# A change to a kernel

A Trainium2 kernel in raw Bass. Each change is traced through the code before it is run; then its result is given, and at the end why.

## The inputs

From the reference program:

~~~python
D_MODEL = 1024
BATCH = 1
SEQ = 2048
DEPTH = 2
GRID_W = 64
CTX_LEN = 256
HEAD_DIM = 64
ROPE_BASE = 10000.0
LN_EPS = 1e-5
A_HEADS = D_MODEL // 256
A_KV_HEADS = A_HEADS // 2
A_GROUP = A_HEADS // A_KV_HEADS
A_WIDTH = A_HEADS * HEAD_DIM
A_KV_WIDTH = A_KV_HEADS * HEAD_DIM
WINDOW = 128
B_HEADS = 3 * D_MODEL // 512
B_QK_DIM = 32
B_V_DIM = 2 * B_QK_DIM
B_QK_WIDTH = B_HEADS * 2 * B_QK_DIM
B_WIDTH = B_HEADS * B_V_DIM
Q_BLOCK = 128
C_HEADS = 3 * D_MODEL // 512
C_WIDTH = C_HEADS * HEAD_DIM
C_GATE_WIDTH = 2 * 2 * C_HEADS
CHUNK = 64
D_MIX = A_WIDTH + B_WIDTH + C_WIDTH
D_IN = 2 * A_WIDTH + 2 * A_KV_WIDTH + 2 * B_QK_WIDTH + 2 * B_WIDTH + 5 * C_WIDTH + C_GATE_WIDTH
ALPHA = (2 * DEPTH) ** 0.25
BETA = (8 * DEPTH) ** -0.25
kernel_name = "hymba_style_diffusion_hybrid_block"
_drawn_inputs = setup_inputs
def setup_inputs(seed: int = 0) -> dict:
    key = jax.random.key(seed)
    ks = jax.random.split(key, 16)
    def nrm(k, shape, s):
        return jax.random.normal(k, shape, jnp.float32) * s
    return {
        "x": nrm(ks[0], (BATCH, SEQ, D_MODEL), 1.0),
        "c": nrm(ks[1], (BATCH, D_MODEL), 1.0),
        "ctx": nrm(ks[2], (BATCH, CTX_LEN, D_MODEL), 1.0),
        "c_ctx": nrm(ks[3], (D_MODEL,), 1.0),
        "w_mod": nrm(ks[4], (DEPTH, D_MODEL, 3 * D_MODEL), 0.5 * D_MODEL ** -0.5),
        "b_mod": nrm(ks[5], (DEPTH, 3 * D_MODEL), 0.02),
        "w_in": nrm(ks[6], (DEPTH, D_MODEL, D_IN), D_MODEL ** -0.5),
        "attn_sink": nrm(ks[7], (DEPTH, A_HEADS), 0.5),
        "diff_lambda": nrm(ks[8], (DEPTH, 4, B_QK_DIM), 0.1),
        "diff_norm_g": 1.0 + nrm(ks[9], (DEPTH, B_V_DIM), 0.02),
        "mlstm_i_bias": nrm(ks[10], (DEPTH, 2, C_HEADS), 0.1),
        "mlstm_f_bias": jnp.linspace(3.0, 6.0, C_HEADS, dtype=jnp.float32) + nrm(ks[11], (DEPTH, 2, C_HEADS), 0.1),
        "mlstm_norm_g": 1.0 + nrm(ks[12], (DEPTH, C_WIDTH), 0.02),
        "w_out": nrm(ks[13], (DEPTH, D_MIX, D_MODEL), BETA * D_MIX ** -0.5),
        "ln_g": 1.0 + nrm(ks[14], (DEPTH, D_MODEL), 0.02),
        "ln_b": nrm(ks[15], (DEPTH, D_MODEL), 0.02),
    }
def setup_inputs(seed=0):
    import zlib
    import numpy as np
    out = dict(_drawn_inputs(seed))
    spreads = {}
    factors = {'ctx': 8.0,
     'c_ctx': 5.493,
     'b_mod': 8.0,
     'attn_sink': 64.0,
     'diff_lambda': 8.0,
     'diff_norm_g': 49.661,
     'mlstm_i_bias': 64.0,
     'mlstm_f_bias': 2.951,
     'mlstm_norm_g': 64.0}
    for name, (base, spread) in spreads.items():
        noise = np.random.default_rng([zlib.crc32(name.encode()), seed]).standard_normal(out[name].shape)
        drawn = base * np.exp(spread * noise) if base else spread * noise
        out[name] = jnp.asarray(drawn.astype(out[name].dtype))
    for name, factor in factors.items():
        out[name] = (out[name] * factor).astype(out[name].dtype)
    return out
~~~

## The kernel

This version passes the check below. Parts that the changes do not touch are left out, as marked.

~~~python
from contextlib import ExitStack
import numpy as np
import concourse.bass as bass
from concourse import mybir
F32 = mybir.dt.float32
BF16 = mybir.dt.bfloat16
ALU = mybir.AluOpType
ACT = mybir.ActivationFunctionType
AX = mybir.AxisListType
P = 128
DM = 1024
KT = DM // P
# ... lines 13 to 17 left out
HD = 64
A_HEADS, A_KV = 4, 2
B_HEADS, B_QK = 6, 32
C_HEADS = 6
# ... lines 22 to 59 left out
def modulation(k, l, names):
    nc, io, d, ps = k.nc, k.io, k.d, k.ps
    with ExitStack() as st:
# ... lines 63 to 67 left out
        w_ld, b_ld, done, added, stored, cols_ld = names["w_ld"], names["b_ld"], names["done"], names["added"], names["stored"], names["cols_ld"]
# ... lines 69 to 103 left out
def natural_project(k, l, hT, s):
    nc, io, d, ps = k.nc, k.io, k.d, k.ps
    with ExitStack() as st:
        sb = k.buffers(st)
        wn = sb("wn", [P, NCH, KT, CW])
        xt = sb("xt", [P, 2, DM])
# ... lines 110 to 113 left out
        w_ld, x_ld, n_st = s["w_ld"], s["x_ld"], s["n_st"]
        turned, h_ready, kept = s["turned"], s["h_ready"], s["kept"]
        prod, evac, v_free, z_free, n_ready = s["prod"], s["evac"], s["v_free"], s["z_free"], s["n_ready"]
# ... lines 117 to 179 left out
        def _(dve):
# ... lines 181 to 190 left out
            def gates(i, u):
# ... lines 192 to 200 left out
                nc.vector.tensor_tensor(nt[:, u, SC:NW], nt[:, u, SC:NW], sz[:, u, :], ALU.mult).then_inc(n_ready, 1)
# ... lines 202 to 217 left out
        def _(act):
            act.sem_inc(v_free, 3)
            def body(i, u):
                base = 12 * i + (6 * u + HEAD)
                act.wait_ge(n_st[u], 32 * i + 16)
                def chunk(c):
                    act.wait_ge(prod, base + (c + 1))
                chunk(0)
                nc.scalar.copy(nt[:, u, VA:SA], ps[:, 2, 0:P])
                nc.scalar.activation(nt[:, u, SA:VB], ps[:, 2, P:CW], ACT.Sigmoid).then_inc(evac, 1)
                chunk(1)
                nc.scalar.copy(nt[:, u, VB:SB], ps[:, 3, 0:CW]).then_inc(v_free, 1)
                chunk(2)
                nc.scalar.activation(nt[:, u, SB:VM], ps[:, 4, 0:CW], ACT.Sigmoid).then_inc(evac, 1)
                chunk(3)
                nc.scalar.copy(nt[:, u, VM:SC], ps[:, 5, 0:CW]).then_inc(v_free, 1)
                chunk(4)
                nc.scalar.activation(nt[:, u, SC:NW], ps[:, 6, 0:CW], ACT.Sigmoid).then_inc(v_free, 1)
                chunk(5)
                nc.scalar.activation(sz[:, u, :], ps[:, 7, 0:CW], ACT.Sigmoid).then_inc(evac, 1)
# ... lines 238 to 241 left out
        def _(pool):
            pool.sem_inc(kept, 2)
            with pool.Fori(0, PAIRS) as i:
                for u in range(2):
                    pool.wait_ge(h_ready, 2 * i + (u + 1))
                    nc.gpsimd.tensor_copy(hT[:, :, bass.ds(i * (2 * P) + u * P, P)], hs[:, u, :, :]).then_inc(kept, 1)
def transposed_project(k, l, hT, s, kinds, first, pairs, out):
# ... lines 249 to 252 left out
    NB = len(TB)
    R = sum(rope) * 4
    with ExitStack() as st:
# ... lines 256 to 264 left out
        w_ld, tab_ld, o_st, prod, evac, rot, rot_free, done, chain = (
            s["w_ld"], s["tab_ld"], s["o_st"], s["prod"], s["evac"], s["rot"], s["rot_free"], s["done"], s["chain"])
        which = 1 if split else 0
        blocks = [(u, b) for u in range(2) for b in range(NB)]
        @block.sync
        def _(sp):
            for u in range(2):
                sp.sem_inc(o_st[u], 16 * parts)
                sp.dma_start(wt[:, u, :, :], io["w_tr"][l, first + u, :, :, :]).then_inc(w_ld[u], 16)
# ... lines 274 to 276 left out
            def store(i, n, u, b):
                sp.wait_ge(done, 2 * NB * i + (n + 3))
                t0, w = TB[b]
                for dst, src in out(i, u, b, t0, w, ob[:, n % 2, :, 0:w]):
                    sp.dma_start(dst, src).then_inc(o_st[n % 2], 16)
            def turn(i, more):
                for n, (u, b) in enumerate(blocks):
                    store(i, n, u, b)
                    if b == NB - 1 and more:
                        sp.wait_ge(prod, 2 * NB * i + NB * (u + 1))
                        sp.dma_start(wt[:, u, :, :], io["w_tr"][l, bass.ds(2 * i + (first + 2 + u), 1), :, :, :]
                                     .rearrange("o p k n -> p (o k) n")).then_inc(w_ld[u], 16)
# ... lines 289 to 292 left out
            for u in range(2):
                sp.wait_ge(o_st[u], 16 * parts * (1 + NB * pairs))
# ... lines 295 to 301 left out
        def _(pe):
            if R:
                pe.wait_ge(tab_ld, 32)
            def body(i):
                r = 0
                for n, (u, b) in enumerate(blocks):
                    if b == 0:
                        pe.wait_ge(w_ld[u], 16 * i + 16)
                    t0, w = TB[b]
                    pe.wait_ge(evac, 2 * NB * i + (n + 1))
                    for j in range(KT):
                        mm = nc.tensor.matmul(ps[:, b, 0:w], wt[:, u, j, :], hT[:, j, t0:t0 + w],
                                              start=(j == 0), stop=(j == KT - 1))
                    mm.then_inc(prod, 1)
                    if rope[u] and b >= 1:
                        pe.wait_ge(evac, 2 * NB * i + (n + NB))
                        pe.wait_ge(rot_free, R * i + (r + 1))
                        nc.tensor.matmul(ps[:, 5 + r % 2, 0:512], perm[:], qs[:, (n - 1) % 2, 0:512],
                                         start=True, stop=True).then_inc(rot, 1)
                        r += 1
            loop(pe, body)
        @block.scalar
        def _(act):
            act.sem_inc(evac, NB)
            def body(i):
                for n, (u, b) in enumerate(blocks):
                    w = TB[b][1]
                    act.wait_ge(prod, 2 * NB * i + (n + 1))
                    act.wait_ge(done, 2 * NB * i + (n + 1))
                    nc.scalar.copy(qs[:, n % 2, 0:w], ps[:, b, 0:w]).then_inc(evac, 1)
            loop(act, body)
        @block.vector
        def _(dve):
            link = Chain(dve, chain)
            steps = 3 * 2 * NB + R
            dve.sem_inc(rot_free, 2)
            dve.sem_inc(done, 2)
            if R:
                dve.wait_ge(tab_ld, 32)
            def body(i):
                link.turn(steps * i)
                r = 0
                for n, (u, b) in enumerate(blocks):
# ... lines 345 to 348 left out
                    dve.wait_ge(o_st[v], 16 * parts * NB * i + 16 * parts * (n // 2 + 1))
                    if rope[u] and b < 4:
                        nc.vector.tensor_tensor(t1[:, v, 0:w], src, tab[:, 0, t0:t0 + w], ALU.mult)
                        dve.wait_ge(rot, R * i + (r + 1))
                        nc.vector.tensor_tensor(t2[:, v, 0:w], ps[:, 5 + r % 2, 0:w], tab[:, 1, t0:t0 + w],
                                                ALU.mult).then_inc(rot_free, 1)
# ... lines 355 to 369 left out
                    last.then_inc(done, 1)
# ... lines 371 to 378 left out
def mlstm_gates(k, l, s, cols, knat, v1):
    nc, io, d, ps = k.nc, k.io, k.d, k.ps
    with ExitStack() as st:
# ... lines 382 to 391 left out
        staged, turned, kept = s["staged"], s["turned"], s["kept"]
        @block.sync
        def _(sp):
# ... lines 395 to 408 left out
            with sp.Fori(0, NT // 2 - 1) as i:
                for u in range(2):
                    sp.wait_ge(turned, 2 * i + (u + 3))
# ... lines 412 to 424 left out
        def _(dve):
# ... lines 426 to 461 left out
            with dve.Fori(0, NT // 2) as i:
                for u in range(2):
                    dve.wait_ge(turned, 2 * i + (u + 1))
                    nc.vector.tensor_copy(turn[:, u, :, :], stat[:, :, bass.ds(i * (2 * P) + u * P, P)]).then_inc(staged, 1)
        @block.scalar
        def _(act):
# ... lines 468 to 476 left out
            act.sem_inc(kept, 2)
            with act.Fori(0, NT // 2) as i:
                for u in range(2):
                    act.wait_ge(turned, 2 * i + (u + 3))
# ... lines 481 to 485 left out
        def _(pe):
            pe.sem_inc(turned, 2)
            with pe.Fori(0, NT // 2) as i:
                for u in range(2):
# ... lines 490 to 496 left out
                    tr.then_inc(turned, 1)
def mlstm_states(k, l, s, cols, knat, v1, states):
    nc, io, d, ps = k.nc, k.io, k.d, k.ps
    with ExitStack() as st:
# ... lines 501 to 504 left out
        d_ld, weighed, prod, stepped = s["d_ld"], s["weighed"], s["prod"], s["stepped"]
        head = [(NT - 2, NT - 1, NT - 1, NT - 2), (NT - 1, NT - 2, 0, NTL - 1)]
        def steps(eng, body):
# ... lines 508 to 520 left out
        def _(pool):
            nc.gpsimd.memset(states[:, NT // 2:NTL, :, :, :], 0.0).then_inc(s["cleared3"], 1)
            def body(n, u, f, b, fn, bn):
                pool.wait_ge(prod, n + 1)
                for way, c in ((0, f), (1, b)):
                    op = nc.gpsimd.tensor_tensor(
                        kw[:, u, way, :, :], knat[:, bass.ds(c, 1), :].rearrange("p o (h e) -> p (o h) e", e=HD),
                        cols[:, bass.ds(c, 1), UPDATE, way * C_HEADS:(way + 1) * C_HEADS].rearrange("p o h -> p (o h)")
                        .unsqueeze(2).to_broadcast([P, C_HEADS, HD]), ALU.mult)
                op.then_inc(weighed, 1)
            steps(pool, body)
        @block.tensor
        def _(pe):
            pe.sem_inc(prod, 2)
            def body(n, u, f, b, fn, bn):
                pe.wait_ge(weighed, n + 1)
                pe.wait_ge(stepped, n + 1)
                for way, c in ((0, f), (1, b)):
                    for p in range(PAIRS_C):
                        mm = nc.tensor.matmul(ps[:, 2 * u + way, p * PV:(p + 1) * PV],
                                              kw[:, u, way, 2 * p:2 * p + 2, :].rearrange("p h e -> p (h e)"),
                                              v1[:, bass.ds(c, 1), 2 * p:2 * p + 2, :].rearrange("p o h e -> p (o h e)"),
                                              start=True, stop=True)
                mm.then_inc(prod, 1)
            steps(pe, body)
        @block.vector
        def _(dve):
            dve.sem_inc(stepped, 1)
# ... lines 549 to 552 left out
            def body(n, u, f, b, fn, bn):
                dve.wait_ge(prod, n + 3)
                dve.wait_ge(stepped, n + 2)
                for way, c, cn in ((0, f, fn), (1, b, bn)):
                    for p in range(PAIRS_C):
                        for h in range(2):
                            half, at = slice(64 * h, 64 * h + 64), slice(h * SV, (h + 1) * SV)
                            state = lambda c: states[half, bass.ds(c, 1), way, p, at].rearrange("p o e -> p (o e)")
                            op = nc.vector.scalar_tensor_tensor(
                                out=state(cn), in0=state(c), scalar=dec[half, way, p, bass.ds(c, 1)],
                                in1=ps[half, 2 * u + way, p * PV + h * SV:p * PV + (h + 1) * SV],
                                op0=ALU.mult, op1=ALU.add)
                op.then_inc(stepped, 1)
            steps(dve, body)
def mlstm_outputs(k, l, s, cols, v1, states):
    nc, io, d, ps = k.nc, k.io, k.d, k.ps
    with ExitStack() as st:
# ... lines 570 to 580 left out
        yt = sb("yt", [P, 2, C_HEADS * HD])
        block = st.enter_context(nc.Block())
        (m_ld, c_ld, y_st, cleared, logits, gated, scored, mixed, intra, inter, inter_free, chain, ready, y_done) = (
            s[n] for n in ("m_ld", "c_ld", "y_st", "cleared2", "logits", "gated", "scored", "mixed", "intra", "inter",
                           "inter_free", "den_steps", "ready", "y_done"))
        LOADS = 5
        @block.sync
        def _(sp):
            sp.dma_start(mask[:], io["causal"]).then_inc(m_ld, 16)
            sp.wait_ge(cleared, 1)
            def load(c, u):
                span = bass.ds(c * P, P)
                pairs = lambda j: d["qkc"][j, :, span].rearrange("(c p) t -> p c t", p=P)
                sp.dma_start(kt[:, u, :, :], pairs(1)).then_inc(c_ld[u], 16)
                sp.dma_start(qt[:, u, :, :], pairs(0)).then_inc(c_ld[u], 16)
                for h in range(2):
                    half = slice(64 * h, 64 * h + 64)
                    sp.dma_start(qd[half, u, :, h, :], pairs(0)[half, :, :]).then_inc(c_ld[u], 16)
                sp.dma_start(ur[:, u, :, :], d["u"][:, span].partition_broadcast(P)).then_inc(c_ld[u], 16)
            def store(c, u):
                sp.wait_ge(y_done, c + (1 + 2))
                sp.dma_start(d["y"][bass.ds(c * P, P), 640:DM], yt[:, u, :]).then_inc(y_st[u], 16)
            for u in range(2):
                sp.sem_inc(y_st[u], 16)
# ... lines 605 to 623 left out
        def _(pe):
# ... lines 625 to 643 left out
            def first():
                score(0, 0, 0)
                incoming(0, 0)
                within(0, 0)
            def body(c, u, i, more):
                if more:
                    score(c + 1, 1 - u, i + u)
                    pe.wait_ge(inter_free, 2 * c + 2)
                    incoming(c + 1, 1 - u)
                    within(c + 1, 1 - u)
# ... lines 654 to 663 left out
        def _(dve):
# ... lines 665 to 675 left out
            def mix(c, u):
                dve.wait_ge(scored, c + 1)
                dve.wait_ge(gated, c + 1)
                for way in range(2):
                    span = slice(way * C_HEADS, (way + 1) * C_HEADS)
                    nc.vector.tensor_tensor(mt[:, span, :].rearrange("p n t -> p (n t)"),
                                            ps[:, 0:2, :].rearrange("p b t -> p (b t)")[:, 0:C_HEADS * P],
                                            gate[:, u, span, :].rearrange("p n t -> p (n t)"), ALU.mult).then_inc(mixed, 1)
            def finish(c, u):
# ... lines 685 to 688 left out
                for way in range(2):
                    lo = way * C_HEADS
                    nc.vector.tensor_tensor(
# ... lines 692 to 694 left out
                        .to_broadcast([P, PAIRS_C, 2, SV]), ALU.mult).then_inc(inter_free, 1)
# ... lines 696 to 707 left out
            def first():
                logit(0, 0, 0)
                mix(0, 0)
            def body(c, u, i, more):
                if more:
                    logit(c + 1, 1 - u, i + u)
                finish(c, u)
                if more:
                    mix(c + 1, 1 - u)
            over_chunks(dve, first, body)
        @block.gpsimd
        def _(pool):
            pool.sem_inc(y_done, 2)
# ... lines 721 to 737 left out
def window(k, l, s):
# ... lines 739 to 741 left out
    with ExitStack() as st:
# ... lines 743 to 755 left out
        yt = sb("yt", [P, 2, A_HEADS * HD])
        block = st.enter_context(nc.Block())
        c_ld, ld, y_st, cleared, scored, maxed, chain, weighed, turned, ev_a, ev_d, summed, o_out, back, y_done = (
# ... lines 759 to 773 left out
        def _(sp):
# ... lines 775 to 779 left out
            def load(n, u, local):
                for g in range(A_KV):
                    sp.dma_start(qt[64 * g:64 * g + 64, u, 2 * g:2 * g + 2, :],
                                 d["qa"][g, :, bass.ds(n * P, P)].rearrange("(h e) t -> e h t", e=HD)).then_inc(ld[u], 16)
                if local:
                    sp.dma_start(kw[:, u, :], d["ka"][:, bass.ds(n * P, 3 * WIN)]).then_inc(ld[u], 16)
                    sp.dma_start(vw[:, u, :, :], d["va"][bass.ds(n * P, 3 * WIN), :].rearrange("(c p) v -> p c v", p=P)
                                 ).then_inc(ld[u], 16)
            def store(n, u):
                sp.wait_ge(y_done, n + 1)
                sp.dma_start(d["y"][bass.ds(n * P, P), 0:A_HEADS * HD], yt[:, u, :]).then_inc(y_st[u], 16)
            for u in range(2):
                sp.sem_inc(y_st[u], 16)
                load(u, u, True)
            def turn(i, local):
                for u in range(2):
                    sp.wait_ge(summed, 4 * i + (2 * u + 4))
# ... lines 797 to 806 left out
        def _(pe):
            pe.sem_inc(summed, 2)
            pe.sem_inc(turned, 2)
# ... lines 810 to 822 left out
            def turn(n, g, nk, more=None):
# ... lines 824 to 826 left out
                for t in range(nk):
                    bank, at = banks(nk)[t]
                    if t == 4 and more is not None:
                        pe.wait_ge(y_done, more)
# ... lines 831 to 833 left out
                tr.then_inc(turned, 1)
            def values(n, u, g, nk):
# ... lines 836 to 843 left out
                mm.then_inc(summed, 1)
# ... lines 845 to 849 left out
            def body(n, u, i, nk, mask, before):
                pe.wait_ge(ld[u], 64 * i + (64 if nk == 5 else 32))
                score(n, u, 0, nk, mask)
                if before:
                    pnk = 2 if (nk == 2 and u == 1) else 5
                    turn(n - 1, 1, pnk)
                    values(n - 1, 1 - u, 1, pnk)
                score(n, u, 1, nk, mask)
                if before:
                    turn_back(n - 1)
                turn(n, 0, nk, n if before else None)
                values(n, u, 0, nk)
# ... lines 862 to 867 left out
        def _(act):
            act.sem_inc(ev_a, 1)
            act.sem_inc(weighed, 2)
            def weigh(n, u, h, nk):
                act.wait_ge(maxed, 4 * n + (h + 2))
                act.wait_ge(turned, 2 * n + (h // 2 + 1))
# ... lines 874 to 878 left out
            def move(n, g, nk):
                act.wait_ge(turned, 2 * n + (g + 3))
                act.wait_ge(summed, 2 * n + (g + 1))
# ... lines 882 to 886 left out
            def body(n, u, i, nk, mask, before):
                weigh(n, u, 0, nk)
                weigh(n, u, 1, nk)
                if before:
                    move(n - 1, 1, 2 if (nk == 2 and u == 1) else 5)
                weigh(n, u, 2, nk)
                weigh(n, u, 3, nk)
                move(n, 0, nk)
            blocks(act, body, lambda n, nk: move(n - 1, 1, nk))
        @block.vector
        def _(dve):
# ... lines 898 to 902 left out
            nc.vector.tensor_scalar(nsink[:], sink[:], -1.0, None, ALU.mult).then_inc(maxed, 1)
            dve.wait_ge(maxed, 1)
            dve.sem_inc(ev_d, 1)
            dve.sem_inc(o_out, 1)
            def most(n, u, h, nk):
# ... lines 908 to 910 left out
                nc.vector.tensor_scalar(nm[:, u, h:h + 1], mx[:, u, h:h + 1], -SCALE, nsink[:, h:h + 1],
                                        ALU.mult, ALU.min).then_inc(maxed, 1)
            def move(n, g, nk):
                dve.wait_ge(turned, 2 * n + (g + 3))
                dve.wait_ge(summed, 2 * n + (g + 1))
# ... lines 916 to 919 left out
            def take_sums(n):
                dve.wait_ge(summed, 2 * n + 4)
                dve.wait_ge(back, n) if not isinstance(n, int) or n > 0 else None
                nc.vector.tensor_copy(ot[:], ps[:, 7, 0:2 * P]).then_inc(o_out, 1)
            def finish(n, u, turn_of):
# ... lines 925 to 929 left out
                nc.vector.tensor_tensor(
# ... lines 931 to 933 left out
                    ALU.mult).then_inc(y_done, 1)
            def body(n, u, i, nk, mask, before):
                link.turn(6 * n - 2 if before else 0)
                most(n, u, 0, nk)
                most(n, u, 1, nk)
                if before:
                    move(n - 1, 1, 2 if (nk == 2 and u == 1) else 5)
                    take_sums(n - 1)
                most(n, u, 2, nk)
                most(n, u, 3, nk)
                if before:
                    finish(n - 1, 1 - u, 16 * i + 16 * u)
                move(n, 0, nk)
# ... lines 947 to 953 left out
GB = 2
# ... lines 955 to 962 left out
def stack_loads(sp, sem, d, dst_q, dst_k, h, m, q_span, k_span):
    rows = bass.ds(h * (2 * B_QK) + m * B_QK, B_QK)
# ... lines 965 to 971 left out
def lambdas(k, l, s, nlam):
    nc, io = k.nc, k.io
    with ExitStack() as st:
        sb = k.buffers(st)
        lv, pv, e, li = sb("lv", [P, 4, B_QK]), sb("pv", [P, 2, B_QK]), sb("e", [P, 2]), sb("li", [P, 1])
        ld, steps, exps = s["lam_ld"], s["lam_steps"], s["lam_exps"]
        block = st.enter_context(nc.Block())
        @block.sync
        def _(sp):
            sp.dma_start(lv[:], io["diff_lambda"][l, :, :].partition_broadcast(P)).then_inc(ld, 16)
            sp.dma_start(li[:], io["lam_init"][l, 0:1].partition_broadcast(P)).then_inc(ld, 16)
        @block.vector
        def _(dve):
            link = Chain(dve, steps)
            dve.wait_ge(ld, 32)
# ... lines 987 to 993 left out
        def _(act):
            act.wait_ge(steps, 2)
            nc.scalar.activation(e[:], e[:], ACT.Exp).then_inc(exps, 1)
def differential(k, l, s, nlam):
    nc, io, d, ps = k.nc, k.io, k.d, k.ps
    SCALE = B_QK ** -0.5
    with ExitStack() as st:
# ... lines 1001 to 1012 left out
        yt = sb("yt", [P, 2, GB, HD])
        block = st.enter_context(nc.Block())
        s_ld, v_ld, y_st = s["s_ld"], s["v_ld"], s["y_st"]
        v_ready, cleared, scored, maxed, chain, weighed, mixed, turned, ev_a, ev_d, half_summed, summed, o_out, back, y_done = (
# ... lines 1017 to 1043 left out
        def _(sp):
# ... lines 1045 to 1052 left out
            def store(h, w, g, slot):
                sp.wait_ge(y_done, w + 1)
                sp.dma_start(d["y"][bass.ds(g * GQ, GQ), bass.ds(h * HD + 256, HD)].rearrange("(b p) e -> p b e", p=P),
                             yt[:, slot, :, :]).then_inc(y_st[slot], 16)
            for slot in range(2):
                sp.sem_inc(y_st[slot], 16)
                values(0, slot)
            stacks(0, 0)
            for half in range(2):
                sp.wait_ge(v_ld[half], 16)
                sp.sem_inc(v_ready[half], NG)
            sp.wait_ge(s_ld, 16 * STACK_LOADS)
            stacks(1, 1)
            for h in range(B_HEADS):
                more = h + 1 < B_HEADS
# ... lines 1068 to 1074 left out
                if more:
                    sp.wait_ge(summed, NG * (h + 1))
                    values(h + 1, 1)
                    for half in range(2):
                        sp.wait_ge(v_ld[half], 16 * (h + 2))
                        sp.sem_inc(v_ready[half], NG)
# ... lines 1081 to 1087 left out
        def _(pe):
# ... lines 1089 to 1099 left out
            def turn(n, v, pieces):
                for j in pieces:
# ... lines 1102 to 1112 left out
                    tr.then_inc(turned, 1)
            def values(w, slot, part):
# ... lines 1115 to 1127 left out
                if part == 3:
                    mm.then_inc(summed, 1)
# ... lines 1130 to 1164 left out
        def _(act):
            act.sem_inc(weighed, EX)
            act.sem_inc(ev_a, 1)
            def weigh(n, v, m, old):
                act.wait_ge(maxed, 2 * n + (m + 1))
                for e, (lo, hi, banks) in enumerate(EXP_PARTS):
                    if m == 0 and e == EX - 1 and old:
                        act.wait_ge(turned, 5 * (n - 2) + 5)
                    nc.scalar.activation(pr[:, v, m, lo:hi], row[:, lo:hi], ACT.Exp, bias=nm[:, v, m:m + 1],
                                         scale=SCALE, accum_out=sums[:, v, m, e:e + 1]).then_inc(weighed, 1)
            def move(n, at, j):
                t0, nt = PIECES[j]
                act.wait_ge(turned, 5 * n + (j + 1))
                nc.scalar.copy(pt[:, at // 2, t0:t0 + nt, (at % 2) * P:(at % 2 + 1) * P],
                               ps[:, 5 + j % 2, 0:nt * P].rearrange("p (t q) -> p t q", q=P)).then_inc(ev_a, 1)
            def body(h, hs, g, w, at):
                for b in at.blocks:
                    n, v = UB * w + b, b % 2
                    old, last = at.block(b - 2), at.block(b - 1)
                    if old:
                        move(n - 2, (b - 2) % UB, 2)
                    if not at.tail:
                        weigh(n, v, 0, old)
                    if old:
                        move(n - 2, (b - 2) % UB, 3)
                    if last:
                        if b % 2 == 1 and at.group(b // 2 - 2):
                            act.wait_ge(summed, 2 * w + (b // 2 - 1))
                        move(n - 1, (b - 1) % UB, 0)
                    if not at.tail:
                        weigh(n, v, 1, old)
                    if last:
                        move(n - 1, (b - 1) % UB, 1)
            turns(act, body)
        @block.vector
        def _(dve):
            link = Chain(dve, chain)
            for counter in (ev_d, o_out, back):
                dve.sem_inc(counter, 1)
# ... lines 1204 to 1206 left out
            def most(n, v, m):
# ... lines 1208 to 1214 left out
                nc.vector.tensor_scalar(nm[:, v, m:m + 1], mx[:, m, 2:3], mx[:, m, 3:4], -SCALE,
                                        ALU.max, ALU.mult).then_inc(maxed, 1)
# ... lines 1217 to 1223 left out
            def mix(v, lo, hi):
                nc.vector.scalar_tensor_tensor(out=pr[:, v, 0, lo:hi], in0=pr[:, v, 1, lo:hi], scalar=cc[:, v, :],
                                               in1=pr[:, v, 0, lo:hi], op0=ALU.mult, op1=ALU.add).then_inc(mixed, 1)
            def move(n, at):
                t0, nt = PIECES[4]
                dve.wait_ge(turned, 5 * n + 5)
                nc.vector.tensor_copy(pt[:, at // 2, t0:t0 + nt, (at % 2) * P:(at % 2 + 1) * P],
                                      ps[:, 5, 0:nt * P].rearrange("p (t q) -> p t q", q=P)).then_inc(ev_d, 1)
            def take_sums(w):
                dve.wait_ge(summed, w + 1)
                dve.wait_ge(back, w + 1)
                nc.vector.tensor_copy(ot[0:HD, :], ps[0:HD, 7, 0:GQ]).then_inc(o_out, 1)
            def finish(w, slot, stored, r):
                dve.wait_ge(back, w + 2)
                dve.wait_ge(y_st[slot], stored)
                nc.vector.tensor_tensor(yt[:, slot, :, :], ps[:, 5, 256:512].rearrange("p (b e) -> p b e", e=P)[:, :, 0:HD],
                                        recent[:, r:r + GB].unsqueeze(2).to_broadcast([P, GB, HD]), ALU.mult).then_inc(y_done, 1)
# ... lines 1241 to 1270 left out
def differential_context(k, l, s, nlam):
    nc, io, d, ps = k.nc, k.io, k.d, k.ps
    SCALE = B_QK ** -0.5
    QB = CTX // P
    with ExitStack() as st:
# ... lines 1276 to 1284 left out
        yt = sb("yt", [P, QB, B_HEADS, HD])
        block = st.enter_context(nc.Block())
        s_ld, y_st, cleared, scored, chain, weighed, turned, summed, back = (
# ... lines 1288 to 1296 left out
        def _(sp):
            def load(h, u):
                for m in range(2):
                    stack_loads(sp, s_ld[u], d, lambda m, a: qst[:, u, m, a, :], lambda m, a: kst[:, u, m, a, :], h, m, ctx, ctx)
                sp.dma_start(vt[:, u, :, :], d["nat"][SEQ:TOK, bass.ds(h * HD + VB, HD)].rearrange("(c p) v -> p c v", p=P)
                             ).then_inc(s_ld[u], 16)
            for u in range(2):
                load(u, u)
            with sp.Fori(0, B_HEADS // 2 - 1) as i:
                for u in range(2):
                    sp.wait_ge(summed, 2 * i + (u + 1))
                    load(2 * i + (u + 2), u)
            sp.wait_ge(chain, STEPS * B_HEADS)
            sp.dma_start(d["y"][ctx, 256:640].rearrange("(b p) e -> p b e", p=P),
                         yt[:].rearrange("p b h e -> p b (h e)")).then_inc(y_st, 16)
            sp.wait_ge(y_st, 16)
        @block.tensor
        def _(pe):
            pe.wait_ge(cleared, 1)
            def body(h, u, i):
                pe.wait_ge(s_ld[u], 16 * LOADS * i + 16 * LOADS)
                for b in range(QB):
                    for m in range(2):
                        for a in range(2):
                            mm = nc.tensor.matmul(ps[:, b, m * CTX:(m + 1) * CTX], qst[:, u, m, a, b * P:(b + 1) * P],
                                                  kst[:, u, m, a, :], start=(a == 0), stop=(a == 1))
                mm.then_inc(scored, 1)
                pe.wait_ge(chain, STEPS * h + 6)
                for t in range(QB):
                    for b in range(QB):
                        tr = nc.tensor.transpose(ps[:, 2, (2 * t + b) * P:(2 * t + b + 1) * P],
                                                 pr[:, b, 0, t * P:(t + 1) * P], k.ident[:])
                tr.then_inc(turned, 1)
                pe.wait_ge(chain, STEPS * h + 7)
                for t in range(QB):
                    mm = nc.tensor.matmul(ps[0:HD, 3, 0:CTX], vt[:, u, t, :], pt[:, t, :], start=(t == 0), stop=(t == QB - 1))
                mm.then_inc(summed, 1)
                pe.wait_ge(chain, STEPS * h + 8)
                for b in range(QB):
                    tr = nc.tensor.transpose(ps[:, 4, b * P:(b + 1) * P], ot[:, b * P:(b + 1) * P], k.ident[:])
                tr.then_inc(back, 1)
# ... lines 1338 to 1340 left out
            def body(h, u, i):
                act.wait_ge(chain, STEPS * h + 2)
                for b in range(QB):
                    for m in range(2):
                        nc.scalar.activation(pr[:, b, m, :], ps[:, b, m * CTX:(m + 1) * CTX], ACT.Exp,
                                             bias=nm[:, b, m:m + 1], scale=SCALE,
                                             accum_out=sums[:, b, m:m + 1]).then_inc(weighed, 1)
            heads(act, body)
        @block.vector
        def _(dve):
            link = Chain(dve, chain)
            nc.vector.memset(ot[:], 0.0).then_inc(cleared, 1)
            def body(h, u, i):
# ... lines 1354 to 1356 left out
                link(nc.vector.tensor_scalar(nm[:], mx[:], -SCALE, None, ALU.mult))
                dve.wait_ge(weighed, 4 * h + 4)
                link(nc.vector.reciprocal(rl[:], sums[:]))
                for b in range(QB):
                    op = nc.vector.scalar_tensor_tensor(out=cc[:, b, :], in0=sums[:, b, 0:1], scalar=nlam[:],
                                                        in1=rl[:, b, 1:2], op0=ALU.mult, op1=ALU.mult)
                link(op)
                for b in range(QB):
                    link(nc.vector.scalar_tensor_tensor(out=pr[:, b, 0, :], in0=pr[:, b, 1, :], scalar=cc[:, b, :],
                                                        in1=pr[:, b, 0, :], op0=ALU.mult, op1=ALU.add))
                dve.wait_ge(turned, h + 1)
                link(nc.vector.tensor_copy(pt[:].rearrange("p t q -> p (t q)"), ps[:, 2, :]))
                dve.wait_ge(summed, h + 1)
                link(nc.vector.tensor_copy(ot[0:HD, :], ps[0:HD, 3, 0:CTX]))
                dve.wait_ge(back, h + 1)
                link(nc.vector.tensor_tensor(yt[:, :, bass.ds(h, 1), :].rearrange("p b o e -> p b (o e)"),
                                             ps[:, 4, 0:CTX].rearrange("p (b t) -> p b t", b=QB)[:, :, 0:HD],
                                             rl[:, :, 0:1].to_broadcast([P, QB, HD]), ALU.mult))
                assert link.n == STEPS
            heads(dve, body)
def output(k, l, s):
    nc, io, d, ps = k.nc, k.io, k.d, k.ps
    NH = B_HEADS + C_HEADS
    A = A_HEADS * HD
    W = 512
    with ExitStack() as st:
        sb = k.buffers(st)
        wo = sb("wo", [P, KT, DM])
        gn = sb("gn", [P, NH, HD])
        keep = sb("keep", [P, 1])
        gate = sb("gate", [P, 2, DM])
        lng, lnb = sb("lng", [P, DM]), sb("lnb", [P, DM])
        xt, yt, gt = (sb(n, [P, 2, DM]) for n in ("xt", "yt", "gt"))
        sq = sb("sq", [P, 2, NH, HD])
        ss, sr, rr = (sb(n, [P, 2, NH]) for n in ("ss", "sr", "rr"))
        yT = sb("yT", [P, 2, KT, P])
        res = sb("res", [P, 2, DM])
        ot = sb("ot", [P, 2, DM])
# ... lines 1395 to 1405 stand in the diff
                for u in range(2):
                    body(2 * i + u, u, i, 0, True)
            for u in range(2):
                body(NTL - 2 + u, u, PAIRS - 2, 0, True)
            for u in range(2):
# ... lines 1411 to 1419 stand in the diff
            def store(t, u, latent):
                sp.wait_ge(done, t + 3)
                sp.dma_start(d["x"][bass.ds(t * P, P), :], ot[:, u, :]).then_inc(o_st[u], 16)
                if latent:
                    sp.dma_start(k.out[bass.ds(t * P, P), :], ot[:, u, :]).then_inc(o_st[u], 16)
# ... lines 1425 to 1430 stand in the diff
            sp.dma_start(keep[:], io["lam_keep"][l, 0:1].partition_broadcast(P)).then_inc(w_ld, 16)
            for r in range(2):
                sp.dma_start(gate[:, r, :], d["mod"][r, 2 * DM:].partition_broadcast(P)).then_inc(w_ld, 16)
            sp.dma_start(lng[:], io["ln_g"][l, :].partition_broadcast(P)).then_inc(w_ld, 16)
            sp.dma_start(lnb[:], io["ln_b"][l, :].partition_broadcast(P)).then_inc(w_ld, 16)
# ... lines 1436 to 1444 stand in the diff
                store(NTL + u, u, False)
            for u in range(2):
                sp.wait_ge(o_st[u], 32 + 32 * (PAIRS - 1) + 16)
        @block.tensor
        def _(pe):
            pe.sem_inc(turned, 1)
            def turn(t, u):
                pe.wait_ge(ready, t + 1)
                pe.wait_ge(moved, t + 1)
                for j in range(KT):
                    tr = nc.tensor.transpose(ps[:, j // 4, (j % 4) * P:(j % 4 + 1) * P], yt[:, u, j * P:(j + 1) * P], k.ident[:])
                tr.then_inc(turned, 1)
            def product(t, u):
                pe.wait_ge(moved, t + 2)
                pe.wait_ge(taken, t + 1)
                for n in range(DM // W):
                    for j in range(KT):
                        mm = nc.tensor.matmul(ps[:, 2 + 2 * u + n, :], yT[:, u, j, :], wo[:, j, n * W:(n + 1) * W],
                                              start=(j == 0), stop=(j == KT - 1))
                mm.then_inc(prod, 1)
            def first():
                turn(0, 0)
                pe.wait_ge(w_ld, 16 * (B_HEADS + 7))
            def body(t, u, i, r, more):
                if more:
                    turn(t + 1, 1 - u)
                product(t, u)
            tiles(pe, first, body)
# ... lines 1473 to 1502 stand in the diff
                for n in range(2):
                    op = nc.scalar.copy(yT[:, u, 4 * n:4 * n + 4, :].rearrange("p k t -> p (k t)"), ps[:, n, :])
                op.then_inc(moved, 1)
            def after(t, u):
                act.wait_ge(s["varied"], t + 1)
# ... lines 1508 to 1522 stand in the diff
                link(nc.vector.reduce_sum(ss[:, u, :], sq[:, u, :, :], AX.X))
                nc.vector.tensor_scalar(ss[:, u, :], ss[:, u, :], 1.0 / HD, EPS, ALU.mult, ALU.add).then_inc(s["summed"], 1)
                dve.wait_ge(roots, t + 1)
# ... lines 1526 to 1535 stand in the diff
                link(nc.vector.scalar_tensor_tensor(out=res[:, u, :], in0=xt[:, u, :], scalar=ALPHA, in1=res[:, u, :],
                                                    op0=ALU.mult, op1=ALU.add))
                for n in range(2):
                    op = nc.vector.bn_stats(bn[:, u, n, :], res[:, u, n * W:(n + 1) * W])
                link(op)
                nc.vector.memset(sd[:, u, 1:2], 0.0)
                link(nc.vector.bn_aggr(mv[:, u, :], bn[:, u, :, :].rearrange("p n s -> p (n s)")))
                nc.vector.tensor_scalar(mv[:, u, 1:2], mv[:, u, 1:2], EPS, None, ALU.add).then_inc(s["varied"], 1)
                dve.wait_ge(s["rooted"], t + 1)
                link(nc.vector.reciprocal(sd[:, u, 1:2], sd[:, u, 0:1]))
                nc.vector.tensor_scalar(res[:, u, :], res[:, u, :], mv[:, u, 0:1], sd[:, u, 1:2],
                                        ALU.subtract, ALU.mult).then_inc(centred, 1)
            def first():
                before(0, 0, 0)
                assert link.n == PRE
            def body(t, u, i, r, more):
# ... lines 1552 to 1558 stand in the diff
    on = lambda name: stages is None or name in stages
    if on("c"):
        with ExitStack() as st:
            mlstm(k, l, k.semaphores(st, "mlstm", (
                "cleared", "g_ld", "v_ld", "gate_steps", "gate_exps", "row_st", "staged", "turned", "kept",
                "d_ld", "weighed", "prod", "stepped", "m_ld", "cleared2", "cleared3", "logits", "gated", "scored", "mixed",
                "intra", "inter", "inter_free", "den_steps", "ready", "y_done"), {"k_ld": 2, "c_ld": 2, "y_st": 2}))
    if on("a"):
        with ExitStack() as st:
            window(k, l, k.semaphores(st, "window", (
                "c_ld", "cleared", "scored", "maxed", "chain", "weighed", "turned", "ev_a", "ev_d", "summed", "o_out",
                "back", "y_done"), {"ld": 2, "y_st": 2}))
    if on("b"):
        with ExitStack() as st:
            nlam = st.enter_context(k.nc.sbuf_tensor("nlam", [P, 1], F32))
            s = k.semaphores(st, "diff", (
                "lam_ld", "lam_steps", "lam_exps", "s_ld", "cleared", "scored", "maxed",
                "chain", "weighed", "mixed", "turned", "ev_a", "ev_d", "half_summed", "summed", "o_out", "back", "y_done", "xy_st",
                "x_cleared", "x_scored", "x_chain", "x_weighed", "x_turned", "x_summed", "x_back"), {"v_ready": 2, "v_ld": 2, "y_st": 2, "xs_ld": 2})
            lambdas(k, l, s, nlam)
            differential(k, l, s, nlam)
            differential_context(k, l, s, nlam)
# ... lines 1581 to 1588 stand in the diff
    keep[32:64, P - 1::P] = 0.0
    t = np.arange(P)
    causal = np.stack([np.where(t[:, None] <= t[None], 0.0, NEG), np.where(t[:, None] >= t[None], 0.0, NEG)], 1)
    q, j = np.arange(P)[:, None], np.arange(3 * WIN)[None]
    near = np.abs(j - WIN - q) <= WIN
    window = np.stack([near & (j >= WIN), near, near & (j < 2 * WIN)], 1)
    lam = np.array([[0.8 - 0.6 * np.exp(-0.3 * n)] for n in range(DEPTH)])
    return {"lam_init": lam.astype(np.float32), "lam_keep": (1.0 - lam).astype(np.float32),
            "window": np.where(window, 0.0, NEG).astype(np.float32), "keep": keep, "causal": causal.astype(np.float32)}
def setup(k):
    nc, io, d = k.nc, k.io, k.d
    with ExitStack() as st:
# ... lines 1601 to 1629 left out
def program(nc, io, out, d, stages):
    with ExitStack() as stack:
# ... lines 1632 to 1638 left out
        with nc.Fori(0, DEPTH if stages is None or "2" in stages else 1) as l:
            with ExitStack() as st:
                modulation(k, l, k.semaphores(st, "mod", ("b_ld", "done", "added", "stored", "cols_ld"), {"w_ld": 3}))
            with nc.sbuf_tensor("hT", [P, KT, TOK], F32) as hT:
                with ExitStack() as st:
                    natural_project(k, l, hT, k.semaphores(
                        st, "nat", ("turned", "h_ready", "kept", "prod", "evac", "v_free", "z_free", "n_ready"),
                        {"w_ld": NCH, "x_ld": 2, "n_st": 2}))
# ... lines 1647 to 1650 left out
                tb = lambda i, u, b, t0, w, ob: [
                    (d["qkb"][u, part, bass.ds(i * P, P), t0:t0 + w], ob[:, part, :]) for part in range(3)]
                tc = lambda i, u, b, t0, w, ob: [(d["qkc"][u, bass.ds(i * P, P), t0:t0 + w], ob[:, 0, :])]
                for kinds, first, pairs, out_of in ((("rope_a", "rope_a"), 0, 1, ta), (("rope_a", 1.0), 2, 1, tk),
                                                    (("rope_b", "rope_b"), 4, 3, tb), ((HD ** -0.5, 1.0), 10, 3, tc)):
                    with ExitStack() as st:
                        transposed_project(k, l, hT, k.semaphores(
                            st, "tr", ("tab_ld", "prod", "evac", "rot", "rot_free", "done", "chain"),
                            {"w_ld": 2, "o_st": 2}), kinds, first, pairs, out_of)
# ... lines 1660 to 1683 left out
def lay_out(inputs):
# ... lines 1685 to 1691 left out
    tiles = [third(qa, 0), third(qa, 1), ka, gate]
    for q, kk in ((qb, kb), (qm, km)):
        for n in range(3):
            tiles += [third(q, n), third(kk, n)]
    tr = np.stack(tiles, 1).reshape(DEPTH, TILES, KT, P, P).transpose(0, 1, 3, 2, 4)
# ... lines 1697 to 1719 left out
~~~

## The check

Each version is built for the chip and then run in the instruction-level simulator with its race detector on. The run must end, and the outputs must be finite and agree with the reference within bounds. A version can fail by a data race, a semaphore race, a deadlock, NaN or inf, wrong values, a read of memory that it has not written, or a refusal by the build. The simulator fills memory that was never written with NaN and refuses most reads of bytes that still belong to an earlier tile.

## Change 1, to the kernel above

~~~diff
--- before.py
+++ after.py
@@ -1395,11 +1395,11 @@
         bn = sb("bn", [P, 2, 2, 6])
         mv, sd = sb("mv", [P, 2, 2]), sb("sd", [P, 2, 2])
         block = st.enter_context(nc.Block())
-        w_ld, ld, o_st, squared, steps, roots, gains, ready, turned, moved, prod, taken, centred, done = (
-            s[n] for n in ("w_ld", "ld", "o_st", "squared", "steps", "roots", "gains", "ready", "turned", "moved",
+        w_ld, ld, x_ld, o_st, squared, steps, roots, ready, turned, moved, prod, taken, centred, done = (
+            s[n] for n in ("w_ld", "ld", "x_ld", "o_st", "squared", "steps", "roots", "ready", "turned", "moved",
                            "prod", "taken", "centred", "done"))
         PAIRS = NT // 2
-        PRE, POST = 3, 5
+        PRE, POST = 4, 5
         def tiles(eng, first, body):
             first()
             with eng.Fori(0, NTL // 2 - 1) as i:
@@ -1411,9 +1411,10 @@
                 body(NTL + u, u, PAIRS - 1, 1, u == 0)
         @block.sync
         def _(sp):
+            def load_x(t, u):
+                sp.dma_start(xt[:, u, :], d["x"][bass.ds(t * P, P), :]).then_inc(x_ld[u], 16)
             def load(t, u):
                 rows = bass.ds(t * P, P)
-                sp.dma_start(xt[:, u, :], d["x"][rows, :]).then_inc(ld[u], 16)
                 sp.dma_start(yt[:, u, :], d["y"][rows, :]).then_inc(ld[u], 16)
                 for lo, hi, src in ((0, A, SA), (A, A + 384, SB), (A + 384, DM, SC)):
                     sp.dma_start(gt[:, u, lo:hi], d["nat"][rows, src:src + hi - lo]).then_inc(ld[u], 16)
@@ -1425,6 +1426,7 @@
             for u in range(2):
                 sp.sem_inc(o_st[u], 32)
                 load(u, u)
+                load_x(u, u)
             for h in range(B_HEADS):
                 sp.dma_start(gn[:, h, :], io["diff_norm_g"][l, :].partition_broadcast(P)).then_inc(w_ld, 16)
             sp.dma_start(gn[:, B_HEADS:, :].rearrange("p h e -> p (h e)"), io["mlstm_norm_g"][l, :].partition_broadcast(P)).then_inc(w_ld, 16)
@@ -1436,9 +1438,12 @@
             sp.dma_start(wo[:], io["w_out"][l, :, :, :]).then_inc(w_ld, 16)
             def turn(i, more):
                 for u in range(2):
+                    if more:
+                        sp.wait_ge(turned, 2 * i + (u + 2))
+                        load(2 * i + (u + 2), u)
+                        sp.wait_ge(s["varied"], 2 * i + (u + 1))
+                        load_x(2 * i + (u + 2), u)
                     store(2 * i + u, u, True)
-                    if more:
-                        load(2 * i + (u + 2), u)
             with sp.Fori(0, PAIRS - 1) as i:
                 turn(i, True)
             for u in range(2):
@@ -1473,30 +1478,20 @@
         @block.gpsimd
         def _(pool):
             pool.sem_inc(done, 2)
-            def before(t, u, i):
-                pool.wait_ge(ld[u], 80 * i + 80)
-                y = yt[:, u, A:].rearrange("p (h e) -> p h e", e=HD)
-                nc.gpsimd.tensor_tensor(sq[:, u, :, :], y, y, ALU.mult).then_inc(squared, 1)
-                g = gt[:, u, A:].rearrange("p (h e) -> p h e", e=HD)
-                nc.gpsimd.tensor_tensor(g, g, gn[:], ALU.mult).then_inc(gains, 1)
+            pool.sem_inc(s["scaled"], 2)
             def after(t, u, i):
                 pool.wait_ge(centred, t + 1)
                 pool.wait_ge(o_st[u], 32 * i + 32)
                 nc.gpsimd.tensor_tensor(ot[:, u, :], res[:, u, :], lng[:], ALU.mult).then_inc(s["scaled"], 1)
-                pool.wait_ge(s["scaled"], t + 1)
+                pool.wait_ge(s["scaled"], t + 3)
                 nc.gpsimd.tensor_tensor(ot[:, u, :], ot[:, u, :], lnb[:], ALU.add).then_inc(done, 1)
-            def first():
-                pool.wait_ge(s["gn_ready"], 1)
-                before(0, 0, 0)
-            def body(t, u, i, r, more):
-                if more:
-                    before(t + 1, 1 - u, i + u)
-                after(t, u, i)
-            tiles(pool, first, body)
+            tiles(pool, lambda: None, lambda t, u, i, r, more: after(t, u, i))
         @block.scalar
         def _(act):
             act.sem_inc(moved, 1)
-            def before(t, u):
+            def before(t, u, i):
+                act.wait_ge(ld[u], 64 * i + 64)
+                nc.scalar.square(sq[:, u, :, :], yt[:, u, A:].rearrange("p (h e) -> p h e", e=HD)).then_inc(squared, 1)
                 act.wait_ge(s["summed"], t + 1)
                 nc.scalar.sqrt(sr[:, u, :], ss[:, u, :]).then_inc(roots, 1)
                 act.wait_ge(turned, t + 2)
@@ -1508,15 +1503,16 @@
                 nc.scalar.sqrt(sd[:, u, 0:1], mv[:, u, 1:2]).then_inc(s["rooted"], 1)
             def body(t, u, i, r, more):
                 if more:
-                    before(t + 1, 1 - u)
+                    before(t + 1, 1 - u, i + u)
                 after(t, u)
-            tiles(act, lambda: before(0, 0), body)
+            tiles(act, lambda: before(0, 0, 0), body)
         @block.vector
         def _(dve):
             dve.sem_inc(taken, 2)
             dve.wait_ge(w_ld, 16 * (B_HEADS + 7))
             gb = gn[:, 0:B_HEADS, :]
             nc.vector.tensor_scalar(gb, gb, keep[:], None, ALU.mult).then_inc(s["gn_ready"], 1)
+            dve.wait_ge(s["gn_ready"], 1)
             link = Chain(dve, steps)
             def before(t, u, i):
                 dve.wait_ge(squared, t + 1)
@@ -1526,10 +1522,12 @@
                 link(nc.vector.reciprocal(rr[:, u, :], sr[:, u, :]))
                 y = yt[:, u, A:].rearrange("p (h e) -> p h e", e=HD)
                 link(nc.vector.tensor_tensor(y, y, rr[:, u, :].unsqueeze(2).to_broadcast([P, NH, HD]), ALU.mult))
-                dve.wait_ge(gains, t + 1)
+                link(nc.vector.tensor_tensor(y, y, gn[:], ALU.mult))
                 nc.vector.tensor_tensor(yt[:, u, :], yt[:, u, :], gt[:, u, :], ALU.mult).then_inc(ready, 1)
-            def after(t, u, r):
+            def after(t, u, i, r):
                 dve.wait_ge(prod, t + 1)
+                dve.wait_ge(x_ld[u], 16 * i + 16)
+                dve.wait_ge(s["scaled"], t + 1)
                 link(nc.vector.tensor_tensor(res[:, u, :], ps[:, 2 + 2 * u:4 + 2 * u, :].rearrange("p n w -> p (n w)"),
                                              gate[:, r, :], ALU.mult))
                 dve.sem_inc(taken, 1)
@@ -1552,7 +1550,7 @@
                 link.turn(PRE + (PRE + POST) * t if more else PRE * NT + POST * (NT - 1))
                 if more:
                     before(t + 1, 1 - u, i + u)
-                after(t, u, r)
+                after(t, u, i, r)
                 assert link.n == POST + (PRE if more else 0)
             tiles(dve, first, body)
 def later_stages(k, l, stages):
@@ -1581,8 +1579,8 @@
     if on("o"):
         with ExitStack() as st:
             output(k, l, k.semaphores(st, "out", (
-                "w_ld", "squared", "steps", "roots", "gains", "ready", "turned", "moved", "prod", "taken", "centred",
-                "done", "scaled", "gn_ready", "summed", "varied", "rooted"), {"ld": 2, "o_st": 2}))
+                "w_ld", "squared", "steps", "roots", "ready", "turned", "moved", "prod", "taken", "centred",
+                "done", "scaled", "gn_ready", "summed", "varied", "rooted"), {"ld": 2, "x_ld": 2, "o_st": 2}))
 def more_constants():
     keep = np.ones((64, TOK), np.float32)
     keep[0:32, 0::P] = 0.0
~~~

### Trace

1. Diff in order.
- Unpack: `gains` goes, `x_ld` arrives. `PRE` goes from 3 to 4.
- SP: the `xt` load moves from `load` into `load_x` on `x_ld[u]`. `load` keeps `yt` plus three `gt` pieces on `ld[u]`.
- Preload: adds `load_x(u, u)`.
- `turn`: loads for t+2 now come before the store of t, gated by `turned` and `varied`.
- Pool: the square, the `gt*gn` product and the `gn_ready` wait go. `scaled` starts at 2 and Pool's own wait is t+3.
- Scalar: waits on `ld`, squares `yt` into `sq` and increments `squared`.
- Vector: self-wait on `gn_ready`, new linked `y*gn`, waits on `x_ld` and `scaled`, extra argument to `after`.
- Semaphore list: `gains` out, `x_ld` in as a pair.

2. Trip numbers: x has 2048 rows and the context 256, so NTL=16, NT=18 and PAIRS=9. `tiles` runs i=0..6 for tiles 0..13, then 14, 15 with i=7, then 16, 17 with i=8. `before(t + 1, 1 - u, i + u)` gives tile 1 slot 1 count 0, tile 2 slot 0 count 1, tile 16 slot 0 count 8, and tile 17 slot 1 count 8. All match t//2.

3. Load counts. `load` now issues 1+3 = 4 DMAs, 64 per tile. `act.wait_ge(ld[u], 64 * i + 64)` asks 64 for tile 0, 128 for tile 2 and 576 for tile 16. Nine loads per slot give 576. Each wait is for everything issued so far. Could the next load's early increments fill it? Load t+2 follows `turned` ≥ t+2, which follows `ready`, then `squared`, then the Scalar wait on `ld`. No two tiles' loads are in flight together on one slot, so the Trainium skill's DMA warning on shared semaphores is met. `x_ld[u]` asks 16i+16. Load_x(t+2) follows `varied` ≥ t+1, which follows Vector's `x_ld` wait for t. Closed.

4. Are `yt` and `gt` overwritten too early? `turned` starts at 1, so the transposes of tile t bring it to t+2. SP waits `2 * i + (u + 2)`, which is t+2: 2 for tile 0, 3 for tile 1, 17 for tile 15. The transposes are the last readers of `yt[u]`. Vector's last read of `gt[u]` is the multiply that increments `ready`, and PE waits `ready` ≥ t+1 before the transposes. Scalar's square reads `yt` before `squared`, which Vector waits for. No Pool access to `gt` remains. Ordered.

5. Is `xt` overwritten too early? Its only reader is the linked `scalar_tensor_tensor` in `after(t)`. `varied` comes after that, through the linked bn_stats and bn_aggr. SP waits `2 * i + (u + 1)` = t+1, so tile t has been consumed. The old protection was `done`; the new one is earlier but sufficient.

6. Buffer `sq`: Scalar's square of tile t rewrites the slot that `reduce_sum` read for t-2. Scalar's `before(t-2)` waited `summed` ≥ t-1, and that increment sits on the op after the linked reduce. Ordered. The reader waits `squared` ≥ t+1, and the square of t is the (t+1)th increment. Shapes: 1024-256 = 768 = 12×64, matching `sq`. SBUF to SBUF fp32 on ScalarE is legal, and Square is a ScalarE function.

7. Buffer `res`: removing Pool's `before` also removes an indirect order. Formerly `squared` for tile t+1 showed Pool past the multiply of t-1. Does anything now keep Vector from overwriting `res[u]` while Pool reads tile t-2? `dve.wait_ge(s["scaled"], t + 1)`: with the start of 2, Pool's multiply of t-2 brings `scaled` to 2+(t-1) = t+1. Tiles 0 and 1 ask 1 and 2, both covered by the initial 2. Tile 2 asks 3, which needs tile 0's multiply. Tile 17 asks 18, met by tile 15's. Closed by that line.

8. Pool's own wait: after tile t's multiply, `scaled` is t+3, and the wait is t+3, before `lnb` is added into `ot`. Pool alone increments this semaphore. Tile 0's multiply waits `centred` ≥ 1, which needs Vector past its `scaled` wait, so the +2 is already in. `ot[u]` is guarded by `o_st` 32i+32: start 32, each latent store adds 32. For tile 16 it is 288 = 32+8·32. Unchanged.

9. Do `lng` and `lnb` lose their load guard with the `gn_ready` wait? Pool now first waits `centred` ≥ 1. Vector produces that after `dve.wait_ge(w_ld, 16 * (B_HEADS + 7))` = 208. Loads: 6+1 for gn, 1 keep, 2 gate, 2 for lng and lnb, 1 wo = 13, times 16 = 208. Everything has landed.

10. Vector reads all of `gn` in `y*gn`. The six B heads are rewritten in place by `keep`. The same engine needs a completion wait, since the Trainium skill's Vector engine page says the DRAIN does not make read-after-write safe. `dve.wait_ge(s["gn_ready"], 1)` supplies it. The C heads come under the `w_ld` wait.

11. Chain counts. PRE links: reduce_sum, reciprocal, y*rr, y*gn = 4. The op after each link relies on it: y*gn follows linked y*rr, and the final multiply follows linked y*gn. POST links: gate multiply, ALPHA add, bn_stats, bn_aggr, reciprocal = 5. A body starts at 4+9t: 4 at t=0, 13 at t=1. The last, t=17, starts at 4·18+5·17 = 157 = 4+9·17. Both asserts hold. The body of `Chain` is left out; its use here is as before.

12. Deadlock check. SP for tile 0: `turned` ≥ 2 needs load(0) and the `w_ld` loads; load(2); `varied` ≥ 1 needs before(1), product(0) and x_ld(0), all preloaded. Then load_x(2), and store(0) needs `done` ≥ 3 from Pool after `centred` ≥ 1. Next `turned` ≥ 3 for tile 1 is available from before(1), load(3) goes, and `varied` ≥ 2 comes from body(1), which first needs before(2), i.e. load(2), already issued. Middle, t=8: load(10) needs the transposes of 8 and load_x(10) needs after(8), whose body needs before(9), loaded at t=7. Last, t=15: loads 17, waits `varied` ≥ 16, whose body needs before(16), loaded at t=14. Scalar's order before(t+1), after(t) matches Vector's. No cycle.

13. Final stores: SP's loop i=0..7 stores 0..15 and loads 2..17, then stores 16, 17. `o_st` reaches 32+256+16 = 304, the awaited value. DRAM rows of d["x"] read at t+2 precede their own store, and rows t differ.

14. Math: y·rr·gn·gt equals the former y·rr·(gt·gn) up to rounding. The A columns are still multiplied by `gt` only. Other names: `gains` has no use left in the printed lines, and `s["x_ld"]` is created with two entries.

15. Weighing: no fault found. The riskiest new access is Vector's rewrite of `res[u]` with Pool's `before` removed, closed by `dve.wait_ge(s["scaled"], t + 1)` with the initial 2. Next is the early reload of `yt`/`gt`, closed by the wait on `turned`. What remains is the builder's acceptance of `nc.scalar.square`. The forecast is a pass.

Verdict before the run: it passes the check (chance of passing: 90 in 100).

### Result

The version passed the check.

## Why change 1 passed

A near version failed with a data race:

~~~text
RaceCondition: Single-core race (core 0)
WRITE(res_27) without proper synchronization with prior op READ(res_27) which is Pool instruction #108, but this WRITE is only synchronized with Pool instructions through #107.
Prior Instruction I-12600 :  PL TensorTensor wait:S[out_o_st1_26]>=256 out=[dt.float32@ot_27_set+1024:[[2048, 128], [1, 1024]]] in=[dt.float32@res_27_set+1024:[[2048, 128], [1, 1024]], dt.float32@lng_27_set:[[1024, 128], [1, 1024]]] op=AluOpType.mult  update:S[out_scaled_26]++1
[cut]
~~~

From that version to this one:

~~~diff
--- before.py
+++ after.py
@@ -1479,9 +1479,10 @@
         def _(pool):
             pool.sem_inc(done, 2)
+            pool.sem_inc(s["scaled"], 2)
             def after(t, u, i):
                 pool.wait_ge(centred, t + 1)
                 pool.wait_ge(o_st[u], 32 * i + 32)
                 nc.gpsimd.tensor_tensor(ot[:, u, :], res[:, u, :], lng[:], ALU.mult).then_inc(s["scaled"], 1)
-                pool.wait_ge(s["scaled"], t + 1)
+                pool.wait_ge(s["scaled"], t + 3)
                 nc.gpsimd.tensor_tensor(ot[:, u, :], ot[:, u, :], lnb[:], ALU.add).then_inc(done, 1)
             tiles(pool, lambda: None, lambda t, u, i, r, more: after(t, u, i))
@@ -1527,4 +1528,5 @@
                 dve.wait_ge(prod, t + 1)
                 dve.wait_ge(x_ld[u], 16 * i + 16)
+                dve.wait_ge(s["scaled"], t + 1)
                 link(nc.vector.tensor_tensor(res[:, u, :], ps[:, 2 + 2 * u:4 + 2 * u, :].rearrange("p n w -> p (n w)"),
                                              gate[:, r, :], ALU.mult))
~~~

The weak place is Vector's rewrite of `res[:, u, :]` for tile t while Pool may still be multiplying tile t-2 out of that slot. In the passing version `dve.wait_ge(s["scaled"], t + 1)` orders them: `pool.sem_inc(s["scaled"], 2)` plus the t-1 multiplies through tile t-2 make exactly t+1. The old kernel got this order from Pool's own `squared` increment, which followed its earlier multiplies; the change moved the square to Scalar.

The near version lacks that wait. Its message names Pool's multiply reading `res_27` at +1024 with `wait:S[out_o_st1_26]>=256`; 32i+32 = 256 gives i=7, so slot 1, tile 15. The unordered write is therefore likely Vector's gate multiply of tile 17.

Up to tile 16, `before(t + 1, ...)` runs before `after(t, ...)` and depends on a load that SP issues only after waiting for `done` of tile t-2. Tile 17 has no next tile. Its newest Pool evidence is `load_x(17)`, issued after `store(14)`, which covers tile 14's add, consistent with "only synchronized with Pool instructions through #107" against read #108.

The deciding rule, from the message, is that the write must be synchronised with the prior read. Pool's new start of 2 and its wait of t+3 keep the counts matched.

The trace in hindsight. Step 7 decided it: it asked what replaced the order lost with Pool's `before`, and closed it with the `scaled` wait, 18 for tile 17, met by tile 15's multiply (2+16).



Step 7 treats the exposure as general. It did not note that the SP loads already order tiles up to 16, so the wait decides only tile 17.

Step 11 rested on the unprinted body of `Chain`; the run supports its use. The result also settles step 15's doubt whether the build accepts `nc.scalar.square`. The early reloads of steps 4 and 5 passed the race detector. How either version behaves on a chip is not run.

To carry over. When work moves off an engine, list the orders its semaphore increments carried for that engine's other accesses, and recheck the last tile, where no next tile's load supplies the order by chance.
